# A change to a kernel

A Trainium2 kernel in Tile for eight cores. Each change is traced through the code before it is run; then its result is given, and at the end why.

## The inputs

From the reference program:

~~~python
D_MODEL = 1024
BATCH = 1
SEQ = 256
DEPTH = 2
N_HYB = (DEPTH + 1) // 2
N_REC = DEPTH // 2
NORM_EPS = 1e-6
CONV_K = 4
D_FF = 2816
D_SSM = D_MODEL
SSM_HEAD_DIM = 64
SSM_HEADS = D_SSM // SSM_HEAD_DIM
SSM_GROUPS = 2
SSM_STATE = 128
SSM_CONV_DIM = D_SSM + 2 * SSM_GROUPS * SSM_STATE
SSD_CHUNK = 128
FOX_HEAD_DIM = 128
FOX_HEADS = 8
D_FOX = FOX_HEADS * FOX_HEAD_DIM
Q_BLOCK = 128
HYB_IN = D_SSM + SSM_CONV_DIM + SSM_HEADS + 3 * D_FOX + FOX_HEADS
D_RNN = D_MODEL
RNN_BLOCKS = 8
RNN_BLOCK = D_RNN // RNN_BLOCKS
RG_LRU_C = 8.0
kernel_name = "hybrid_ssd_fox_rglru_macaron_sandwich"
~~~

The reference program's inputs, by name, type and shape, before any split over the cores:

~~~text
x: bfloat16 [1, 256, 1024]
norm_g: bfloat16 [2, 6, 1024]
ffn_w_in: bfloat16 [2, 2, 1024, 5632]
ffn_w_out: bfloat16 [2, 2, 2816, 1024]
hyb_w_in: bfloat16 [1, 1024, 5656]
ssm_conv_w: bfloat16 [1, 4, 1536]
ssm_conv_b: bfloat16 [1, 1536]
ssm_dt_bias: bfloat16 [1, 16]
ssm_a_log: bfloat16 [1, 16]
ssm_d: bfloat16 [1, 16]
ssm_norm_g: bfloat16 [1, 1024]
fox_b_f: bfloat16 [1, 8]
hyb_w_out: bfloat16 [1, 2048, 1024]
rec_w_in: bfloat16 [1, 1024, 2048]
rec_conv_w: bfloat16 [1, 4, 1024]
rec_conv_b: bfloat16 [1, 1024]
rec_w_a: bfloat16 [1, 8, 128, 128]
rec_b_a: bfloat16 [1, 1024]
rec_w_x: bfloat16 [1, 8, 128, 128]
rec_b_x: bfloat16 [1, 1024]
rec_lambda: bfloat16 [1, 1024]
rec_w_out: bfloat16 [1, 1024, 1024]
~~~

## The kernel

This version passes the check below. Parts that the changes do not touch are left out, as marked.

~~~python
import contextlib
import numpy as np
import concourse.bass as bass
from concourse import mybir
BF = mybir.dt.bfloat16
I32 = mybir.dt.int32
F32 = mybir.dt.float32
ALU = mybir.AluOpType
ACT = mybir.ActivationFunctionType
AX = mybir.AxisListType
ALL = ("core_a", "core_b", "hbm")
P = 128
NC = 8
NT = 128
TS = NT // NC
D = 1024
DC = 8
# ... lines 18 to 38 left out
def kernel(tc, ins, outs):
# ... lines 40 to 69 left out
    with (
        tc.sbuf_pool(name="wts", bufs=1) as W,
        tc.sbuf_pool(name="per", bufs=1) as S,
        tc.sbuf_pool(name="wk", bufs=2) as K,
        tc.psum_pool(name="ps", bufs=1) as PS,
    ):
        def st(shape, dt, name):
            return S.tile(shape, dt, name=name)
        one_buf = {"junk", "L1", "M1", "seg", "bc", "vt"}
        shared_tag = {"aa": "zc", "tta": "zz", "d1": "gmk", "ix": "gcx", "uu": "y2", "thr": "L", "x2": "sgx", "x3": "y1",
                      "hr": "ysm", "xc": "sqy", "sw": "lg", "dr": "sqy"}
        def kt(shape, dt, name, bufs=None):
            return K.tile(shape, dt, name=name, tag=shared_tag.get(name, name), bufs=1 if name in one_buf and name not in shared_tag else bufs)
        def mm_t(dt=F32, n=512, tag="mm", bufs=3):
            return PS.tile([P, n], dt, name=tag, tag=tag, bufs=bufs)
        xtok = [st([P, D], BF, f"xtok{h}") for h in range(2)]
        cbt = st([P, 528], BF, "cbt")
        gst = st([96, P], BF, "gst")
        xown = st([2 * TS, D], BF, "xown")
        nc.scalar.preload_act_table_set("natural_log_exp_and_others")
        nc.sync.dma_start(out=xtok[0][:], in_=ins["x"][0, 0:P, :])
# ... lines 91 to 96 stand in the diff
        nc.gpsimd.dma_start(out=pst[60:61, :], in_=ins["ssm_norm_g"][:, :])
        pid_s = nc.sync.partition_id()
        ident = cbt[:, 0:128]
        ones = cbt[:, 128:256]
        maskU = cbt[:, 256:384]
        sel = cbt[:, 384:400]
        win = {}
        wout = {}
        for i in range(2):
            win[i] = W.tile([P, DC, 2, FP], BF, name=f"win{i}")
            nc.vector.memset(win[i][:, :, :, FF:FP], 0.0)
            wout[i] = W.tile([P, 3, D], BF, name=f"wout{i}")
            nc.vector.memset(wout[i][96:128, 2, :], 0.0)
        todo = []
        def queue_load(dst, src, first):
            todo.append((dst, src, first))
        def load_now(n):
            for _ in range(n):
                dst, src, _f = todo.pop(0)()
                nc.sync.dma_start(out=dst, in_=src)
        def load_after(gate, n):
            for _ in range(n):
                dst, src, first = todo.pop(0)()
                nc.gpsimd.tensor_copy(out=first, in_=gate)
                nc.sync.dma_start(out=dst, in_=src)
        def queue_ffn(i):
            l, j = divmod(i, 2)
            src = ins["ffn_w_in"][l, j].rearrange("(c p) f -> p c f", p=P)
            wsrc = ins["ffn_w_out"][l, j]
# ... lines 126 to 131 left out
            def lout(k):
                if k == 0:
                    if i > 1:
                        wout[i] = wout[i - 2]
                o = wout[i]
                if k == 0:
                    return o[:, 0:2, :], wsrc[0:256, :].rearrange("(m p) f -> p m f", p=P), o[0:1, 0, 0:1]
                return o[0:96, 2, :], wsrc[256:352, :], o[0:1, 2, 0:1]
            todo.extend([lambda: lin(0), lambda: lin(1), lambda: lout(0), lambda: lout(1)])
        queue_ffn(0)
# ... lines 142 to 149 stand in the diff
        pstr = st([8, P], BF, "pstr")
        hs = st([P, 2], BF, "hs")
        nc.gpsimd.dma_start(out=hs[:], in_=ins["ssm_a_log"][0].partition_broadcast(P))
        bst = st([3, 1], BF, "bst")
        nc.gpsimd.dma_start(out=bst[0:2, :], in_=ins["ssm_dt_bias"][0].rearrange("(a b) -> a b", b=1))
        nc.gpsimd.dma_start(out=bst[2:3, :], in_=ins["fox_b_f"][0].rearrange("(a b) -> a b", b=1))
        nc.sync.dma_start(out=pstr[0:4, :], in_=ins["rec_conv_w"][0])
        for j, n in enumerate(("rec_conv_b", "rec_b_a", "rec_b_x", "rec_lambda")):
            nc.sync.dma_start(out=pstr[4 + j:5 + j, :], in_=ins[n][:, :])
        dsk = st([P, 1], BF, "dsk")
        for j in range(2):
            nc.gpsimd.dma_start(out=dsk[64 * j:64 * j + 64, :], in_=ins["ssm_d"][0, j:j + 1].partition_broadcast(64))
        cft = st([P, 259], F32, "cft")
        nc.sync.dma_start(out=cft[:], in_=cf_d[:, :])
        negm = cft[:, 0:128]
        gmask = cbt[:, 400:528]
        c3t = st([3, 516], F32, "c3t")
        nc.sync.dma_start(out=c3t[:], in_=c3_d[:, :])
        hw = ins["hyb_w_in"][0].rearrange("(c p) f -> p c f", p=P)
        hwin = W.tile([P, DC, 7, P], BF, name="hwin")
        wdf = W.tile([P, DC, 3], BF, name="wdf")
        nc.sync.dma_start(out=wdf[:, :, 0:2], in_=hw[:, :, bass.ds(pid_s * 2 + 2560, 2)])
        nc.sync.dma_start(out=wdf[:, :, 2:3], in_=hw[:, :, bass.ds(pid_s + 5648, 1)])
        hwout = W.tile([P, 2, D], BF, name="hwout")
        def simple(dst, src, first):
            todo.append(lambda: (dst, src, first))
# ... lines 176 to 180 left out
        for j in range(2):
            simple(hwout[:, j, :], ins["hyb_w_out"][0, bass.ds(pid_s * P + 1024 * j, P), :], hwout[0:1, j, 0:1])
# ... lines 183 to 185 left out
        rsrc = ins["rec_w_in"][0].rearrange("(c p) f -> p c f", p=P)
# ... lines 187 to 189 left out
        simple(rwa[:, 0, :], ins["rec_w_a"][0, 0], rwa[0:1, 0, 0:1])
        simple(rwa[:, 1, :], ins["rec_w_x"][0, 0], rwa[0:1, 1, 0:1])
        rwout = W.tile([P, D], BF, name="rwout")
        simple(rwout[:], ins["rec_w_out"][0], rwout[0:1, 0:1])
        queue_ffn(3)
        release = {
# ... lines 196 to 200 left out
        NS = 6
        snd = [[st([P, D + 2 * s], BF, f"snd{s}_{h}") for h in range(2)] for s in range(2)]
        rcv = [[st([P, D + 2 if s == 1 else D], BF, f"rcv{s}_{h}") for h in range(2)] for s in range(NS)]
        rcvF = [st([P, D], BF, f"rcvF{h}") for h in range(2)]
        agr = [[st([P, NC, P], BF, f"agr{s}_{h}") for h in range(2)] for s in range(NS - 1)]
        fin = [st([P, D], BF, f"fin{h}") for h in range(2)]
        shared = [t[:] for r in rcv for t in r] + [t[:] for r in agr for t in r] + [t[:] for t in fin] + [t[:] for t in rcvF]
        with tc.collective(replica_groups=[list(range(8))], shared_outs=shared, sems=4 * NS + 2) as cc:
            sem_i = [0]
            def exch(dst, src, **pat):
                s = cc.sems[sem_i[0]]
                sem_i[0] += 1
                inc = cc.remote_dma_broadcast_einops(dst, src, remote_sem=s, **pat)
                cc.wait_inc(s, inc, acquire=[dst])
# ... lines 215 to 220 left out
            def lut(**kw):
                with tc.issue_after(phase["ld"].ins) if phase["ld"] else contextlib.nullcontext():
                    phase["ops"].append(nc.scalar.activation(**kw))
            def new_phase(name):
                with contextlib.ExitStack() as stack:
                    for i in phase["ops"][-16:]:
                        stack.enter_context(tc.issue_after(i.ins))
                    phase["ld"] = nc.scalar.preload_act_table_set(name)
                phase["ops"] = []
            def newton_rsqrt(dst, v, y, t):
                hs_ = (slice(0, P // 2), slice(P // 2, P))
                nc.vector.tensor_scalar(out=y[:].bitcast(I32), in0=v[:].bitcast(I32), scalar1=-0.5, scalar2=1597463007.0, op0=ALU.mult, op1=ALU.add)
# ... lines 233 to 239 left out
            def warm(gate, n):
# ... lines 241 to 244 left out
            def gain_setup():
# ... lines 246 to 248 left out
            def gain_half():
                for l in range(2):
                    for j in (1, 5):
                        n = l * 6 + j
                        nc.vector.tensor_scalar(out=gT[:, n, :], in0=gT[:, n, :], scalar1=0.5, scalar2=None, op0=ALU.mult)
# ... lines 254 to 258 left out
            def x0_stat(h):
                junk = snd[0][h]
                ssum = kt([P, 1], F32, "ssum")
                if h == 0:
                    nc.scalar.activation(out=junk[:], in_=xtok[h][:], func=ACT.Square, accum_out=ssum[:])
                else:
                    nc.vector.scalar_tensor_tensor(out=junk[:], in0=xtok[h][:], scalar=1.0, in1=xtok[h][:], op0=ALU.mult, op1=ALU.mult, accum_out=ssum[:])
                r = kt([P, 1], F32, "r0")
                nc.scalar.activation(out=r[:], in_=ssum[:], func=ACT.Ln, scale=1.0 / D, bias=epsc[:])
                nc.scalar.activation(out=r[:], in_=r[:], func=ACT.Exp, scale=-0.5)
                dr = kt([P, P], BF, "dr")
                nc.vector.tensor_scalar(out=dr[:], in0=ident, scalar1=r[:], scalar2=None, op0=ALU.mult)
                x0_dr.append(dr)
            def x0_norm(h):
                dr = x0_dr[h]
                xt = st([P, DC, P], BF, f"xn0_{h}")
                xps = [mm_t(tag="y", bufs=2) for _ in range(2)] if h == 0 else [mm_t(tag=g, bufs=1) for g in ("yr", "ss2")]
                for c in range(DC):
                    nc.tensor.matmul(xps[c // 4][:, (c % 4) * P:(c % 4 + 1) * P], xtok[h][:, c * P:(c + 1) * P], dr[:], start=True, stop=True)
                nc.vector.tensor_tensor(out=xt[:, 0:4, :], in0=xps[0][:].rearrange("p (c t) -> p c t", c=4),
                                        in1=gT[:, 0, 0:4].unsqueeze(2).to_broadcast([P, 4, P]), op=ALU.mult)
                for c in (4, 5):
                    nc.scalar.activation(out=xt[:, c, :], in_=xps[1][:, (c - 4) * P:(c - 3) * P], func=ACT.Copy, scale=gT[:, 0, c:c + 1])
                nc.vector.tensor_tensor(out=xt[:, 6:8, :], in0=xps[1][:, 2 * P:4 * P].rearrange("p (c t) -> p c t", c=2),
                                        in1=gT[:, 0, 6:8].unsqueeze(2).to_broadcast([P, 2, P]), op=ALU.mult)
                xn0.append(xt)
# ... lines 285 to 305 left out
            def send(s, h, ys, copy0=nc.vector.tensor_copy):
                o = snd[s % 2][h]
                e0 = copy0(out=o[:, 0:512], in_=ys[0][:])
                e1 = nc.scalar.copy(out=o[:, 512:1024], in_=ys[1][:])
# ... lines 310 to 312 left out
            def ffn_pre(s, i, h):
                xin = act_in(s, h)
# ... lines 315 to 330 left out
                def silu(m):
                    gs = kt([P, P], F32, "h1", bufs=3)
# ... lines 333 to 377 left out
            def post(s, h, gpost, gnext, gnn):
# ... lines 379 to 389 left out
                yr = PS.tile([P, DC, TS], F32, name="yr", tag="yr", bufs=1)
# ... lines 391 to 423 left out
                if last:
# ... lines 425 to 429 left out
                    ob = snd[0][h][0:TS, :]
                    nc.vector.tensor_copy(out=ob[:, 0:512], in_=tps[0][:])
                    nc.scalar.copy(out=ob[:, 512:1024], in_=tps[1][:])
                    exch(fin[h][:], ob, repeat="R a f -> S (R a) f")
# ... lines 434 to 436 left out
                s2 = PS.tile([P, 3, TS], F32, name="s2", tag="ss2", bufs=1)
                for c in range(DC):
                    nc.tensor.matmul(s2[:].rearrange("p k t -> p (k t)"), ones, k[:, c, :, :].rearrange("p k t -> p (k t)"), start=(c == 0), stop=(c == DC - 1))
# ... lines 440 to 443 left out
                nc.vector.tensor_reduce(out=v2[:], in_=q[:].rearrange("p k t -> p t k"), axis=AX.X, op=ALU.add)
                xn = kt([P, DC, TS], F32, f"xres{h}", bufs=2)
                nc.vector.tensor_tensor(out=xn[:], in0=t[:], in1=x[:], op=ALU.add)
                r2 = kt([P, TS], F32, "r2")
                lut(out=r2[:], in_=v2[:], func=ACT.Ln, scale=1.0 / D, bias=epsc[:])
# ... lines 449 to 452 left out
                lut(out=r2[:], in_=r2[:], func=ACT.Exp, scale=-0.5)
                xb = kt([P, DC, TS], BF, "xb")
                nc.vector.tensor_tensor(out=xb[:], in0=t1[:], in1=r2[:].unsqueeze(1).to_broadcast([P, DC, TS]), op=ALU.mult)
                exch(agr[s][h][:], xb[:].rearrange("p c t -> p (c t)"), repeat="R p f -> S p R f")
                load_after(xb[0:1, 0, 0:1], release.get((s, "g", h), 0))
# ... lines 458 to 463 left out
            Xp = acol = b3 = cbuf = dcol = dgr = dgs = pT = ph = pps = rbuf = cl5 = pR = None
            def mixer_setup():
                nonlocal Xp, cbuf, dgs, pT, pps, rbuf
                pps = PS.tile([P, 16], F32, name="pps", tag="y", bufs=2)
                nc.tensor.matmul(pps[:], pst[:], psel[:], start=True, stop=True)
                pT = st([P, 16], F32, "pT")
                nc.vector.tensor_copy(out=pT[:], in_=pps[:])
                dgs = st([P, 15, P], BF, "dgs")
                for j in range(15):
                    nc.vector.tensor_scalar(out=dgs[:, j, :], in0=ident, scalar1=pT[:, j:j + 1], scalar2=None, op0=ALU.mult)
                cbuf = st([P, 3, 3 + 2 * P], BF, "cbuf")
                nc.vector.memset(cbuf[:, :, 0:3], 0.0)
                rbuf = st([P, 3 + 2 * P], BF, "rbuf")
                nc.vector.memset(rbuf[:, 0:3], 0.0)
                Xp = [st([P, 2, P], BF, f"Xp{h}") for h in range(2)]
                for h in range(2):
                    nc.vector.memset(Xp[h][:], 0.0)
            def mixer_setup2():
                nonlocal acol, b3, dcol
                b3 = st([3, 1], F32, "b3")
                nc.vector.tensor_tensor(out=b3[:], in0=bst[:], in1=c3t[:, 387:388], op=ALU.mult)
                nc.vector.tensor_tensor(out=wdf[:], in0=wdf[:], in1=cft[:, 256:259].unsqueeze(1).to_broadcast([P, DC, 3]), op=ALU.mult)
                acol = st([P, 2], F32, "acol")
                nc.scalar.activation(out=acol[:], in_=hs[:], func=ACT.Exp)
                nc.vector.tensor_scalar(out=acol[:], in0=acol[:], scalar1=-1.0, scalar2=None, op0=ALU.mult)
                dcol = st([P, 1], F32, "dcol")
                nc.vector.tensor_copy(out=dcol[:], in_=dsk[:])
            def rec_setup():
                nonlocal dgr, cl5, pR, ph
                ppr = PS.tile([P, 8], BF, name="ppr", tag="y", bufs=2)
                nc.tensor.transpose(ppr[:], pstr[:], ident[0:8, 0:8])
# ... lines 495 to 499 left out
                for j in range(5):
                    nc.vector.tensor_scalar(out=dgr[:, j, :], in0=ident, scalar1=pR[:, j:j + 1], scalar2=None, op0=ALU.mult)
                lb = st([P, 3], F32, "lb")
                nc.scalar.activation(out=lb[:, 0:1], in_=pR[:, 7:8], func=ACT.Abs)
                nc.scalar.activation(out=lb[:, 0:1], in_=lb[:, 0:1], func=ACT.Exp, scale=-1.0)
                nc.scalar.activation(out=lb[:, 0:1], in_=lb[:, 0:1], func=ACT.Ln, bias=1.0)
                nc.vector.tensor_scalar(out=lb[:, 1:2], in0=pR[:, 7:8], scalar1=-1.0, scalar2=0.0, op0=ALU.mult, op1=ALU.max)
                nc.vector.tensor_tensor(out=lb[:, 2:3], in0=lb[:, 0:1], in1=lb[:, 1:2], op=ALU.add)
                cl5 = st([P, 2], F32, "cl5")
                nc.vector.tensor_scalar(out=cl5[:, 0:1], in0=lb[:, 2:3], scalar1=-4.0, scalar2=None, op0=ALU.mult)
                nc.vector.tensor_scalar(out=cl5[:, 1:2], in0=lb[:, 2:3], scalar1=4.0, scalar2=None, op0=ALU.mult)
            sx = [st([P, 3, P], BF, f"sx{h}") for h in range(2)]
            qk = [st([P, 2, P], BF, f"qk{h}") for h in range(2)]
            vn = [st([P, P], BF, f"vn{h}") for h in range(2)]
            cols = [st([P, 6], F32, f"cols{h}") for h in range(2)]
            last0 = st([P, 3], F32, "last0")
            kb1 = st([P, 2 * P], F32, "kb1")
            kb0 = st([P, P], F32, "kb0")
            sndF = xtok
            sndS = snd[1]
# ... lines 520 to 525 stand in the diff
                def conv(o, j):
# ... lines 527 to 706 stand in the diff
                ps = mm_t()
                def proj(j):
                    for c in range(DC):
                        nc.tensor.matmul(ps[:, j * P:(j + 1) * P], rwin[:, c, j, :], xin(c), start=(c == 0), stop=(c == DC - 1))
                proj(1)
                t0 = h * P
                nc.scalar.copy(out=rbuf[:, 3 + t0:3 + t0 + P], in_=ps[:, P:2 * P])
                yield
                pc = mm_t()
                for k in range(4):
                    nc.tensor.matmul(pc[:, 0:P], dgr[:, k, :], rbuf[:, t0 + k:t0 + k + P], start=(k == 0), stop=False)
                nc.tensor.matmul(pc[:, 0:P], dgr[:, 4, :], ones, start=False, stop=True)
                xc = kt([P, P], BF, "xc")
                nc.scalar.copy(out=xc[:], in_=pc[:, 0:P])
# ... lines 721 to 729 left out
                def gate_in():
                    proj(0)
                    nc.scalar.copy(out=gsb[:], in_=ps[:, 0:P])
                    nc.scalar.activation(out=x2[:], in_=ps[:, 0:P], func=ACT.Square)
                    nc.gpsimd.tensor_scalar(out=x2[:], in0=x2[:], scalar1=0.044715, scalar2=1.0, op0=ALU.mult, op1=ALU.add)
                    nc.gpsimd.tensor_tensor(out=x3[:], in0=x2[:], in1=gsb[:], op=ALU.mult)
                def gates():
                    pg = mm_t()
                    for j in range(2):
                        nc.tensor.matmul(pg[:, j * P:(j + 1) * P], rwa[:, j, :], xc[:], start=True, stop=True)
                    lut(out=th[:, 0, :], in_=pg[:, 0:P], func=ACT.Tanh, scale=0.5, bias=ph[:, 5:6])
                    lut(out=th[:, 1, :], in_=pg[:, P:2 * P], func=ACT.Tanh, scale=0.5, bias=ph[:, 6:7])
                    lut(out=tt[:], in_=th[:, 0, :], func=ACT.Tanh, scale=cl5[:, 1:2], bias=cl5[:, 1:2])
                    lut(out=a[:], in_=th[:, 0, :], func=ACT.Exp, scale=cl5[:, 0:1], bias=cl5[:, 0:1])
                    nc.gpsimd.tensor_scalar(out=ix[:], in0=th[:, 1, :], scalar1=1.0, scalar2=None, op0=ALU.add)
                    nc.gpsimd.tensor_tensor(out=ix[:], in0=ix[:], in1=xc[:], op=ALU.mult)
                    nc.gpsimd.tensor_tensor(out=ix[:], in0=ix[:], in1=tt[:], op=ALU.mult)
                if h == 0:
# ... lines 748 to 750 left out
                    lut(out=tg[:], in_=x3[:], func=ACT.Tanh, scale=float(np.sqrt(2.0 / np.pi)))
                    yield
                else:
# ... lines 754 to 757 left out
                    lut(out=tg[:], in_=x3[:], func=ACT.Tanh, scale=float(np.sqrt(2.0 / np.pi)))
                d1 = kt([P, P], F32, "d1")
                nc.vector.scalar_tensor_tensor(out=d1[:], in0=tt[:], scalar=1.0, in1=tt[:], op0=ALU.add, op1=ALU.mult)
# ... lines 761 to 767 left out
                nc.gpsimd.tensor_scalar(out=tg[:], in0=tg[:], scalar1=1.0, scalar2=None, op0=ALU.add)
                nc.gpsimd.tensor_tensor(out=g2[:], in0=tg[:], in1=gsb[:], op=ALU.mult)
                nc.vector.tensor_tensor_scan(out=hsc[h][:], data0=a[:], data1=uu[:], initial=(0.0 if h == 0 else hsc[0][:, P - 1:P]), op0=ALU.mult, op1=ALU.add)
                hr = kt([P, P], BF, "hr")
                nc.vector.scalar_tensor_tensor(out=hr[:], in0=hsc[h][:], scalar=float(0.25 * np.sqrt(2.0)), in1=g2[:], op0=ALU.mult, op1=ALU.mult)
                yield
                ys = [mm_t(tag="y", bufs=2) for _ in range(2)]
                for n in range(2):
                    nc.tensor.matmul(ys[n][:], hr[:], rwout[:, n * 512:(n + 1) * 512], start=True, stop=True)
                send(s, h, ys, nc.vector.tensor_copy if h else nc.scalar.copy)
                yield
            gains = [((0, 1), (0, 2)), ((0, 3), (0, 4)), ((0, 5), (1, 0)), ((1, 1), (1, 2)), ((1, 3), (1, 4)), ((1, 5), None)]
            def post_gen(s, h):
                gp, gn = gains[s]
                return post(s, h, gp, gn, gains[s + 1][1] if s + 1 < len(gains) else None)
            def pre_gen(s, h):
                if s == 1:
                    return hyb_pre(s, h)
                if s == 4:
                    return rec_pre(s, h)
# ... lines 788 to 794 stand in the diff
            def low(fn):
                def go():
                    with tc.high_priority(offset=-250):
                        fn()
                return go
            def after_send(fn):
                def go():
                    with contextlib.ExitStack() as stack:
                        for i in pin:
                            stack.enter_context(tc.issue_after(i.ins))
                        fn()
# ... lines 806 to 817 stand in the diff
                ffn + "B*3 w2 a b*3 w2 b",
            ]
            manual = mybir.EngineType.DVE, mybir.EngineType.Activation, mybir.EngineType.Pool
            with tc.manual_schedule(engines={mybir.EngineType.PE}):
                prev = None
                for s in range(6):
                    streams = {"A": pre_gen(s, 0), "B": pre_gen(s, 1), "a": post_gen(s, 0), "b": post_gen(s, 1), "z": prev}
# ... lines 825 to 829 stand in the diff
~~~

## The check

Each version is built for the chip and then run in the instruction-level simulator with its race detector on. The run must end, and the outputs must be finite and agree with the reference within bounds. A version can fail by a data race, a semaphore race, a deadlock, NaN or inf, wrong values, a read of memory that it has not written, or a refusal by the build. The simulator fills memory that was never written with NaN and refuses most reads of bytes that still belong to an earlier tile. Tile gives a tile its slot at its first write; tiles of one tag take their slots in the order in which the code first writes them, while other ready work may be reordered; a deadlock over slots is found when the kernel is built.

## Change 1, to the kernel above

~~~diff
--- before.py
+++ after.py
@@ -91,6 +91,8 @@
         nc.sync.dma_start(out=cbt[:], in_=cb_d[:, :])
         nc.sync.dma_start(out=gst[:], in_=ins["norm_g"].rearrange("l j (c d) -> (l j c) d", d=P))
         pst = st([61, P], BF, "pst")
+        nc.sync.dma_start(out=pst[0:48, :], in_=ins["ssm_conv_w"][0].rearrange("k (j p) -> (k j) p", p=P))
+        nc.sync.dma_start(out=pst[48:60, :], in_=ins["ssm_conv_b"][0].rearrange("(j p) -> j p", p=P))
         pid_g = nc.gpsimd.partition_id()
         psel = st([61, 16], BF, "psel")
         nc.gpsimd.dma_start(out=psel[:], in_=sel_d[bass.ds(pid_g, 1)].rearrange("g r n -> (g r) n"))
@@ -142,8 +144,6 @@
         load_now(2)
         nc.sync.dma_start(out=xtok[1][:], in_=ins["x"][0, P:2 * P, :])
         load_now(2)
-        nc.sync.dma_start(out=pst[0:48, :], in_=ins["ssm_conv_w"][0].rearrange("k (j p) -> (k j) p", p=P))
-        nc.sync.dma_start(out=pst[48:60, :], in_=ins["ssm_conv_b"][0].rearrange("(j p) -> j p", p=P))
         for h in range(2):
             nc.sync.dma_start(out=xown[h * TS:(h + 1) * TS, :], in_=ins["x"][0, bass.ds(pid_s * TS + h * P, TS), :])
         grp = pid_s // 4
@@ -520,6 +520,16 @@
             def hyb_pre(s, h):
                 xin = act_in(s, h)
                 t0 = h * P
+                nk = (h + 1) * P
+                cl = cols[h]
+                kb = kb1 if h else kb0
+                T = {}
+                def tmp(name, shape, dt=F32, **kw):
+                    T[name] = kt(shape, dt, name, **kw)
+                    return T[name]
+                def ptile(key, tag, shape=(P, 512), dt=F32):
+                    T[key] = PS.tile(list(shape), dt, name=key, tag=tag, bufs={"mm": 3, "y": 2}.get(tag, 1))
+                    return T[key]
                 def proj(o, j):
                     for c in range(DC):
                         nc.tensor.matmul(o, hwin[:, c, j, :], xin(c), start=(c == 0), stop=(c == DC - 1))
@@ -527,180 +537,179 @@
                     for k in range(4):
                         nc.tensor.matmul(o, dgs[:, 4 * j + k, :], cbuf[:, j, t0 + k:t0 + k + P], start=(k == 0), stop=False)
                     nc.tensor.matmul(o, dgs[:, 12 + j, :], ones, start=False, stop=True)
-                p1 = mm_t()
-                for j in (1, 2):
-                    proj(p1[:, j * P:(j + 1) * P], j)
-                    if j == 1:
-                        yield
-                nc.scalar.copy(out=cbuf[:, 1:3, 3 + t0:3 + t0 + P], in_=p1[:, P:3 * P].rearrange("p (j t) -> p j t", j=2))
-                yield
-                p1x = PS.tile([P, P], F32, name="p1x", tag="y", bufs=2)
-                proj(p1x[:], 0)
-                nc.vector.tensor_copy(out=cbuf[:, 0, 3 + t0:3 + t0 + P], in_=p1x[:])
-                load_after(cbuf[0:1, 0, 3 + t0:4 + t0], release.get((s, "x", h), 0))
-                yield
-                pd = PS.tile([3, P], F32, name="pd", tag="y", bufs=2)
-                for c in range(DC):
-                    nc.tensor.matmul(pd[:], wdf[:, c, :], xin(c), start=(c == 0), stop=(c == DC - 1))
-                dtx = kt([3, P], F32, "dtx")
-                nc.scalar.activation(out=dtx[:], in_=pd[:], func=ACT.Identity, bias=b3[:])
-                ab = kt([3, P], F32, "ab")
-                lut(out=ab[:], in_=dtx[:], func=ACT.Abs)
-                mx0 = kt([3, P], F32, "mx0")
-                nc.vector.tensor_scalar(out=mx0[:], in0=dtx[:], scalar1=0.0, scalar2=None, op0=ALU.max)
-                yield
-                p2 = mm_t()
-                proj(p2[:, 0:P], 4)
-                proj(p2[:, P:2 * P], 5)
-                lut(out=ab[:], in_=ab[:], func=ACT.Exp, scale=-1.0)
-                lut(out=ab[:], in_=ab[:], func=ACT.Ln, bias=1.0)
-                nc.vector.tensor_copy(out=qk[h][:].rearrange("p j t -> p (j t)"), in_=p2[:, 0:2 * P])
-                dt3 = kt([3, P], F32, "dt3")
-                nc.vector.tensor_tensor(out=dt3[:], in0=mx0[:], in1=ab[:], op=ALU.add)
-                yield
-                pcb = mm_t()
-                for j in range(3):
-                    conv(pcb[:, j * P:(j + 1) * P], j)
-                gcb = kt([P, 3 * P], F32, "gcb", bufs=1)
-                sgb = kt([P, 3 * P], F32, "sgb", bufs=1)
-                cum3 = kt([3, P], F32, "cum3")
-                nc.vector.tensor_scalar(out=gcb[:], in0=pcb[:, 0:3 * P], scalar1=-43.0, scalar2=None, op0=ALU.max)
-                nc.vector.tensor_tensor_scan(out=cum3[:], data0=c3t[:, 388:516], data1=dt3[:], initial=0.0, op0=ALU.mult, op1=ALU.add)
-                yield
-                lut(out=sgb[:], in_=gcb[:], func=ACT.Exp, scale=-1.0)
-                p3 = mm_t()
-                proj(p3[:, 0:P], 6)
-                proj(p3[:, P:2 * P], 3)
-                vt = kt([P, P], BF, "vt")
-                zc = kt([P, P], F32, "zc")
-                zz = kt([P, P], F32, "zz")
-                lut(out=sgb[:], in_=sgb[:], func=ACT.Ln, bias=1.0)
-                nc.scalar.copy(out=vt[:], in_=p3[:, 0:P])
-                nc.vector.tensor_scalar(out=zc[:], in0=p3[:, P:2 * P], scalar1=-43.0, scalar2=None, op0=ALU.max)
-                lut(out=sgb[:], in_=sgb[:], func=ACT.Exp, scale=-1.0)
-                lut(out=zz[:], in_=zc[:], func=ACT.Exp, scale=-1.0)
-                nc.vector.tensor_tensor(out=sx[h][:, 1:3, :].rearrange("p j t -> p (j t)"), in0=sgb[:, P:3 * P], in1=gcb[:, P:3 * P], op=ALU.mult)
-                nc.gpsimd.tensor_tensor(out=sx[h][:, 0, :], in0=sgb[:, 0:P], in1=gcb[:, 0:P], op=ALU.mult)
-                yield
-                pcum = mm_t()
-                for j in range(3):
-                    nc.tensor.matmul(pcum[:, j * P:(j + 1) * P], c3t[:, j * P:(j + 1) * P], cum3[:], start=True, stop=True)
-                pcol = PS.tile([P, 6], F32, name="pcol", tag="y", bufs=2)
-                nc.tensor.matmul(pcol[:, 0:3], cum3[:], c3t[:, 384:387], start=True, stop=True)
-                nc.tensor.matmul(pcol[:, 3:6], dt3[:], c3t[:, 384:387], start=True, stop=True)
-                cl = cols[h]
-                nk = (h + 1) * P
-                kb = kb1 if h else kb0
-                lut(out=zz[:], in_=zz[:], func=ACT.Ln, bias=1.0)
-                nc.scalar.copy(out=cl[:], in_=pcol[:])
-                if h == 0:
-                    nc.scalar.copy(out=kb1[:, 0:P], in_=pcum[:, 2 * P:3 * P])
-                else:
-                    bc = kt([P, 2], F32, "bc")
-                    nc.vector.tensor_tensor(out=bc[:], in0=last0[:, 0:2], in1=cols[0][:, 0:2], op=ALU.subtract)
-                    nc.vector.tensor_tensor(out=bc[:], in0=bc[:], in1=acol[:], op=ALU.mult)
-                seg = kt([P, 2, P], F32, "seg")
-                for j in range(2):
-                    nc.vector.tensor_scalar(out=seg[:, j, :], in0=pcum[:, j * P:(j + 1) * P], scalar1=cl[:, j:j + 1], scalar2=0.0, op0=ALU.subtract, op1=ALU.max)
-                lut(out=zz[:], in_=zz[:], func=ACT.Exp, scale=-1.0)
-                L = kt([P, 2, P], F32, "L")
-                for j in range(2):
-                    lut(out=L[:, j, :], in_=seg[:, j, :], func=ACT.Exp, scale=acol[:, j:j + 1])
-                if h == 0:
-                    nc.vector.tensor_tensor(out=kb[:, 0:P], in0=pcum[:, 2 * P:3 * P], in1=negm, op=ALU.add)
-                    nc.vector.tensor_copy(out=last0[:], in_=pcum[:].rearrange("p (j t) -> p j t", t=P)[:, 0:3, P - 1])
-                else:
-                    nc.vector.scalar_tensor_tensor(out=kb[:, P:2 * P], in0=pcum[:, 2 * P:3 * P], scalar=last0[:, 2:3], in1=negm, op0=ALU.add, op1=ALU.add)
-                    L1 = kt([P, 2, P], F32, "L1")
+                def f_B():
+                    proj(ptile("p1", "mm")[:, P:2 * P], 1)
+                def f_C():
+                    proj(T["p1"][:, 2 * P:3 * P], 2)
+                    nc.scalar.copy(out=cbuf[:, 1:3, 3 + t0:3 + t0 + P], in_=T["p1"][:, P:3 * P].rearrange("p (j t) -> p j t", j=2))
+                def f_x():
+                    p1x = ptile("p1x", "y", (P, P))
+                    proj(p1x[:], 0)
+                    nc.vector.tensor_copy(out=cbuf[:, 0, 3 + t0:3 + t0 + P], in_=p1x[:])
+                def f_pd():
+                    pd = ptile("pd", "y", (3, P))
+                    for c in range(DC):
+                        nc.tensor.matmul(pd[:], wdf[:, c, :], xin(c), start=(c == 0), stop=(c == DC - 1))
+                    dtx, ab, mx0 = tmp("dtx", [3, P]), tmp("ab", [3, P]), tmp("mx0", [3, P])
+                    nc.scalar.activation(out=dtx[:], in_=pd[:], func=ACT.Identity, bias=b3[:])
+                    lut(out=ab[:], in_=dtx[:], func=ACT.Abs)
+                    nc.vector.tensor_scalar(out=mx0[:], in0=dtx[:], scalar1=0.0, scalar2=None, op0=ALU.max)
+                def f_dt():
+                    ab = T["ab"]
+                    lut(out=ab[:], in_=ab[:], func=ACT.Exp, scale=-1.0)
+                    lut(out=ab[:], in_=ab[:], func=ACT.Ln, bias=1.0)
+                def f_cs():
+                    dt3, cum3 = tmp("dt3", [3, P]), tmp("cum3", [3, P])
+                    nc.vector.tensor_tensor(out=dt3[:], in0=T["mx0"][:], in1=T["ab"][:], op=ALU.add)
+                    nc.vector.tensor_tensor_scan(out=cum3[:], data0=c3t[:, 388:516], data1=dt3[:], initial=0.0, op0=ALU.mult, op1=ALU.add)
+                def f_q():
+                    proj(ptile("p2", "mm")[:, 0:P], 4)
+                def f_k():
+                    proj(T["p2"][:, P:2 * P], 5)
+                    nc.vector.tensor_copy(out=qk[h][:].rearrange("p j t -> p (j t)"), in_=T["p2"][:, 0:2 * P])
+                def f_conv():
+                    pcb = ptile("pcb", "mm")
+                    for j in range(3):
+                        conv(pcb[:, j * P:(j + 1) * P], j)
+                    gcb = tmp("gcb", [P, 3 * P], bufs=1)
+                    tmp("sgb", [P, 3 * P], bufs=1)
+                    nc.vector.tensor_scalar(out=gcb[:], in0=pcb[:, 0:3 * P], scalar1=-43.0, scalar2=None, op0=ALU.max)
+                def f_e1():
+                    lut(out=T["sgb"][:], in_=T["gcb"][:], func=ACT.Exp, scale=-1.0)
+                def f_e2():
+                    lut(out=T["sgb"][:], in_=T["sgb"][:], func=ACT.Ln, bias=1.0)
+                def f_e3():
+                    lut(out=T["sgb"][:], in_=T["sgb"][:], func=ACT.Exp, scale=-1.0)
+                def f_cum():
+                    pcum, pcol = ptile("pcum", "mm"), ptile("pcol", "y", (P, 6))
+                    cum3 = T["cum3"]
+                    nc.tensor.matmul(pcol[:, 0:3], cum3[:], c3t[:, 384:387], start=True, stop=True)
+                    nc.tensor.matmul(pcol[:, 3:6], T["dt3"][:], c3t[:, 384:387], start=True, stop=True)
+                    for j in range(3):
+                        nc.tensor.matmul(pcum[:, j * P:(j + 1) * P], c3t[:, j * P:(j + 1) * P], cum3[:], start=True, stop=True)
+                    nc.scalar.copy(out=cl[:], in_=pcol[:])
+                def f_kb():
+                    pcum = T["pcum"]
+                    if h == 0:
+                        nc.vector.tensor_tensor(out=kb[:, 0:P], in0=pcum[:, 2 * P:3 * P], in1=negm, op=ALU.add)
+                        nc.vector.tensor_copy(out=last0[:], in_=pcum[:].rearrange("p (j t) -> p j t", t=P)[:, 0:3, P - 1])
+                        nc.scalar.copy(out=kb1[:, 0:P], in_=pcum[:, 2 * P:3 * P])
+                    else:
+                        nc.vector.scalar_tensor_tensor(out=kb[:, P:2 * P], in0=pcum[:, 2 * P:3 * P], scalar=last0[:, 2:3], in1=negm, op0=ALU.add, op1=ALU.add)
+                def f_seg():
+                    if h == 1:
+                        bc = tmp("bc", [P, 2])
+                        nc.vector.tensor_tensor(out=bc[:], in0=last0[:, 0:2], in1=cols[0][:, 0:2], op=ALU.subtract)
+                        nc.vector.tensor_tensor(out=bc[:], in0=bc[:], in1=acol[:], op=ALU.mult)
+                    seg = tmp("seg", [P, 2, P])
                     for j in range(2):
-                        lut(out=L1[:, j, :], in_=pcum[:, j * P:(j + 1) * P], func=ACT.Exp, scale=acol[:, j:j + 1], bias=bc[:, j:j + 1])
-                nc.gpsimd.tensor_tensor(out=zz[:], in0=zz[:], in1=zc[:], op=ALU.mult)
-                nc.gpsimd.tensor_scalar(out=zc[:], in0=zz[:], scalar1=pT[:, 15:16], scalar2=None, op0=ALU.mult)
-                yield
-                pS = mm_t()
-                for b in range(h + 1):
-                    nc.tensor.matmul(pS[:, b * P:(b + 1) * P], qk[h][:, 0, :], qk[b][:, 1, :], start=True, stop=True)
-                pv = PS.tile([P, P], BF, name="pv", tag="y", bufs=2)
-                nc.tensor.transpose(pv[:], vt[:], ident)
-                nc.scalar.copy(out=vn[h][:], in_=pv[:])
-                lg = kt([P, 2, P], F32, "lg")[:].rearrange("p b t -> p (b t)")
-                nc.vector.scalar_tensor_tensor(out=lg[:, 0:nk], in0=pS[:, 0:nk], scalar=float(128 ** -0.5), in1=kb[:, 0:nk], op0=ALU.mult, op1=ALU.add)
-                yield
-                pg = mm_t()
-                for b in range(h + 1):
-                    nc.tensor.matmul(pg[:, b * P:(b + 1) * P], sx[b][:, 1, :], sx[h][:, 2, :], start=True, stop=True)
-                px = PS.tile([P, P], BF, name="px", tag="y", bufs=2)
-                nc.tensor.transpose(px[:], sx[h][:, 0, :], ident)
-                for j in range(2):
-                    nc.scalar.activation(out=Xp[h][:, j, 64 * j:64 * j + 64], in_=px[:, 64 * j:64 * j + 64], func=ACT.Copy, scale=cl[:, 3 + j:4 + j])
-                gmk = kt([P, P], F32, "gmk")
-                nc.vector.tensor_tensor(out=gmk[:], in0=pg[:, h * P:(h + 1) * P], in1=maskU, op=ALU.mult)
-                mx = kt([P, 1], F32, "mx")
-                nc.vector.tensor_reduce(out=mx[:], in_=lg[:, 0:nk], axis=AX.X, op=ALU.max, negate=True)
-                pe = kt([P, 2 * P], F32, "pe")
-                rs = kt([P, 1], F32, "rs")
-                lut(out=pe[:, 0:nk], in_=lg[:, 0:nk], func=ACT.Exp, bias=mx[:], accum_out=rs[:])
-                M = kt([P, 2, P], BF, "M")
-                nc.vector.tensor_tensor(out=M[:], in0=L[:], in1=gmk[:].unsqueeze(1).to_broadcast([P, 2, P]), op=ALU.mult)
-                Ms = []
-                if h == 1:
-                    M1 = kt([P, 2, P], BF, "M1")
-                    nc.vector.tensor_tensor(out=M1[:], in0=L1[:], in1=pg[:, 0:P].unsqueeze(1).to_broadcast([P, 2, P]), op=ALU.mult)
-                    Ms.append((0, M1))
-                Ms.append((h, M))
-                ri = kt([P, 1], F32, "ri")
-                nc.vector.reciprocal(out=ri[:], in_=rs[:])
-                pn = kt([P, 2 * P], BF, "pn")
-                nc.vector.tensor_scalar(out=pn[:, 0:nk], in0=pe[:, 0:nk], scalar1=ri[:], scalar2=None, op0=ALU.mult)
-                yield
-                py = PS.tile([P, P], F32, name="py", tag="y", bufs=2)
-                n = 0
-                for b, m in Ms:
+                        nc.vector.tensor_scalar(out=seg[:, j, :], in0=T["pcum"][:, j * P:(j + 1) * P], scalar1=cl[:, j:j + 1], scalar2=0.0, op0=ALU.subtract, op1=ALU.max)
+                def f_L():
+                    L = tmp("L", [P, 2, P])
                     for j in range(2):
-                        nc.tensor.matmul(py[:], Xp[b][:, j, :], m[:, j, :], start=(n == 0), stop=(n == 2 * len(Ms) - 1))
-                        n += 1
-                y1 = kt([P, P], F32, "y1")
-                nc.vector.scalar_tensor_tensor(out=y1[:], in0=sx[h][:, 0, :], scalar=dcol[:], in1=py[:], op0=ALU.mult, op1=ALU.add)
-                yield
-                pt = PS.tile([P, 2 * P], BF, name="pt", tag="y", bufs=2)
-                for b in range(h + 1):
-                    nc.tensor.transpose(pt[:, b * P:(b + 1) * P], pn[:, b * P:(b + 1) * P], ident)
-                pts = kt([P, 2 * P], BF, "pts")
-                nc.vector.tensor_copy(out=pts[:, 0:nk], in_=pt[:, 0:nk])
-                ysm = kt([P, P], BF, "ysm")
-                nc.vector.tensor_tensor(out=ysm[:], in0=y1[:], in1=zc[:], op=ALU.mult)
-                y2 = kt([P, P], F32, "y2")
-                nc.vector.tensor_tensor(out=y2[:], in0=y1[:], in1=zz[:], op=ALU.mult)
-                sqy = kt([P, P], BF, "sqy")
-                nc.scalar.activation(out=sqy[:], in_=y2[:], func=ACT.Square)
-                yield
-                po = PS.tile([P, P], F32, name="po", tag="y", bufs=2)
-                for b in range(h + 1):
-                    nc.tensor.matmul(po[:], vn[b][:], pts[:, b * P:(b + 1) * P], start=(b == 0), stop=(b == h))
-                ob = kt([P, P], BF, "obh")
-                nc.scalar.copy(out=ob[:], in_=po[:])
-                yield
-                pr = PS.tile([P, 1], F32, name="pr", tag="ss", bufs=1)
-                ysS = [mm_t(tag="y", bufs=2) for _ in range(2)]
-                for n in range(2):
-                    nc.tensor.matmul(ysS[n][:], ysm[:], hwout[:, 0, n * 512:(n + 1) * 512], start=True, stop=True)
-                nc.tensor.matmul(pr[:], sqy[:], ones[:, 0:1], start=True, stop=True)
-                o = sndS[h]
-                nc.vector.tensor_copy(out=o[:, D:D + 1], in_=pr[:])
-                nc.scalar.copy(out=o[:, 512:1024], in_=ysS[1][:])
-                nc.vector.tensor_copy(out=o[:, 0:512], in_=ysS[0][:])
-                nc.vector.tensor_tensor(out=o[:, D + 1:D + 2], in0=pr[:], in1=o[:, D:D + 1], op=ALU.subtract)
-                exch(rcv[s][h][:], o[:], rearrange="R (S a) f -> S (R a) f")
-                yield
-                ysF = [mm_t(tag="y", bufs=2) for _ in range(2)]
-                for n in range(2):
-                    nc.tensor.matmul(ysF[n][:], ob[:], hwout[:, 1, n * 512:(n + 1) * 512], start=True, stop=True)
-                oF = sndF[h]
-                nc.vector.tensor_copy(out=oF[:, 0:512], in_=ysF[0][:])
-                nc.scalar.copy(out=oF[:, 512:1024], in_=ysF[1][:])
-                exch(rcvF[h][:], oF[:], rearrange="R (S a) f -> S (R a) f")
-                load_after(oF[0:1, 0:1], release.get((s, "a", h), 0))
-                yield
+                        lut(out=L[:, j, :], in_=T["seg"][:, j, :], func=ACT.Exp, scale=acol[:, j:j + 1])
+                def f_L1():
+                    L1 = tmp("L1", [P, 2, P])
+                    for j in range(2):
+                        lut(out=L1[:, j, :], in_=T["pcum"][:, j * P:(j + 1) * P], func=ACT.Exp, scale=acol[:, j:j + 1], bias=T["bc"][:, j:j + 1])
+                def f_v():
+                    proj(ptile("p3", "y")[:, 0:P], 6)
+                    nc.scalar.copy(out=tmp("vt", [P, P], BF)[:], in_=T["p3"][:, 0:P])
+                def f_z():
+                    proj(T["p3"][:, P:2 * P], 3)
+                    nc.vector.tensor_scalar(out=tmp("zc", [P, P])[:], in0=T["p3"][:, P:2 * P], scalar1=-43.0, scalar2=None, op0=ALU.max)
+                def f_z1():
+                    lut(out=tmp("zz", [P, P])[:], in_=T["zc"][:], func=ACT.Exp, scale=-1.0)
+                def f_z2():
+                    lut(out=T["zz"][:], in_=T["zz"][:], func=ACT.Ln, bias=1.0)
+                def f_z3():
+                    zz = T["zz"]
+                    lut(out=zz[:], in_=zz[:], func=ACT.Exp, scale=-1.0)
+                    nc.gpsimd.tensor_tensor(out=zz[:], in0=zz[:], in1=T["zc"][:], op=ALU.mult)
+                def f_pv():
+                    pv = ptile("pv", "y", (P, P), BF)
+                    nc.tensor.transpose(pv[:], T["vt"][:], ident)
+                    nc.scalar.copy(out=vn[h][:], in_=pv[:])
+                def f_sx():
+                    sgb, gcb = T["sgb"], T["gcb"]
+                    nc.gpsimd.tensor_tensor(out=sx[h][:, 0, :], in0=sgb[:, 0:P], in1=gcb[:, 0:P], op=ALU.mult)
+                    nc.vector.tensor_tensor(out=sx[h][:, 1:3, :].rearrange("p j t -> p (j t)"), in0=sgb[:, P:3 * P], in1=gcb[:, P:3 * P], op=ALU.mult)
+                def f_S():
+                    pS = ptile("pS", "mm")
+                    for b in range(h + 1):
+                        nc.tensor.matmul(pS[:, b * P:(b + 1) * P], qk[h][:, 0, :], qk[b][:, 1, :], start=True, stop=True)
+                    lg = tmp("lg", [P, 2, P])[:].rearrange("p b t -> p (b t)")
+                    nc.vector.scalar_tensor_tensor(out=lg[:, 0:nk], in0=pS[:, 0:nk], scalar=float(128 ** -0.5), in1=kb[:, 0:nk], op0=ALU.mult, op1=ALU.add)
+                    nc.vector.tensor_reduce(out=tmp("mx", [P, 1])[:], in_=lg[:, 0:nk], axis=AX.X, op=ALU.max, negate=True)
+                def f_pe():
+                    pe, rs = tmp("pe", [P, 2 * P]), tmp("rs", [P, 1])
+                    lg = T["lg"][:].rearrange("p b t -> p (b t)")
+                    lut(out=pe[:, 0:nk], in_=lg[:, 0:nk], func=ACT.Exp, bias=T["mx"][:], accum_out=rs[:])
+                def f_pn():
+                    ri, pn = tmp("ri", [P, 1]), tmp("pn", [P, 2 * P], BF)
+                    nc.vector.reciprocal(out=ri[:], in_=T["rs"][:])
+                    nc.vector.tensor_scalar(out=pn[:, 0:nk], in0=T["pe"][:, 0:nk], scalar1=ri[:], scalar2=None, op0=ALU.mult)
+                def f_G():
+                    pg = ptile("pg", "mm")
+                    for b in range(h + 1):
+                        nc.tensor.matmul(pg[:, b * P:(b + 1) * P], sx[b][:, 1, :], sx[h][:, 2, :], start=True, stop=True)
+                    nc.vector.tensor_tensor(out=tmp("gmk", [P, P])[:], in0=pg[:, h * P:(h + 1) * P], in1=maskU, op=ALU.mult)
+                def f_px():
+                    px = ptile("px", "y", (P, P), BF)
+                    nc.tensor.transpose(px[:], sx[h][:, 0, :], ident)
+                    for j in range(2):
+                        nc.scalar.activation(out=Xp[h][:, j, 64 * j:64 * j + 64], in_=px[:, 64 * j:64 * j + 64], func=ACT.Copy, scale=cl[:, 3 + j:4 + j])
+                def f_M():
+                    nc.vector.tensor_tensor(out=tmp("M", [P, 2, P], BF)[:], in0=T["L"][:], in1=T["gmk"][:].unsqueeze(1).to_broadcast([P, 2, P]), op=ALU.mult)
+                def f_M1():
+                    nc.vector.tensor_tensor(out=tmp("M1", [P, 2, P], BF)[:], in0=T["L1"][:], in1=T["pg"][:, 0:P].unsqueeze(1).to_broadcast([P, 2, P]), op=ALU.mult)
+                def f_pt():
+                    pt = ptile("pt", "y", (P, 2 * P), BF)
+                    for b in range(h + 1):
+                        nc.tensor.transpose(pt[:, b * P:(b + 1) * P], T["pn"][:, b * P:(b + 1) * P], ident)
+                    nc.vector.tensor_copy(out=tmp("pts", [P, 2 * P], BF)[:, 0:nk], in_=pt[:, 0:nk])
+                def f_po():
+                    po = ptile("po", "y", (P, P))
+                    for b in range(h + 1):
+                        nc.tensor.matmul(po[:], vn[b][:], T["pts"][:, b * P:(b + 1) * P], start=(b == 0), stop=(b == h))
+                    nc.scalar.copy(out=tmp("obh", [P, P], BF)[:], in_=po[:])
+                def f_py():
+                    py = ptile("py", "y", (P, P))
+                    Ms = [(h, "M")] + ([(0, "M1")] if h else [])
+                    for b, m in Ms:
+                        for j in range(2):
+                            nc.tensor.matmul(py[:], Xp[b][:, j, :], T[m][:, j, :], start=(b == h and j == 0), stop=(m == Ms[-1][1] and j == 1))
+                    nc.vector.scalar_tensor_tensor(out=tmp("y1", [P, P])[:], in0=sx[h][:, 0, :], scalar=dcol[:], in1=py[:], op0=ALU.mult, op1=ALU.add)
+                def f_ysm():
+                    nc.vector.scalar_tensor_tensor(out=tmp("ysm", [P, P], BF)[:], in0=T["y1"][:], scalar=pT[:, 15:16], in1=T["zz"][:], op0=ALU.mult, op1=ALU.mult)
+                    nc.vector.tensor_tensor(out=tmp("y2", [P, P])[:], in0=T["y1"][:], in1=T["zz"][:], op=ALU.mult)
+                def f_sqy():
+                    nc.scalar.activation(out=tmp("sqy", [P, P], BF)[:], in_=T["y2"][:], func=ACT.Square)
+                def f_oF():
+                    ysF = [mm_t(), mm_t()] if h else [mm_t(tag=g, bufs=1) for g in ("yr", "ss2")]
+                    for n in range(2):
+                        nc.tensor.matmul(ysF[n][:], T["obh"][:], hwout[:, 1, n * 512:(n + 1) * 512], start=True, stop=True)
+                    oF = sndF[h]
+                    nc.vector.tensor_copy(out=oF[:, 0:512], in_=ysF[0][:])
+                    nc.scalar.copy(out=oF[:, 512:1024], in_=ysF[1][:])
+                    exch(rcvF[h][:], oF[:], rearrange="R (S a) f -> S (R a) f")
+                    if h == 0:
+                        load_after(oF[0:1, 0:1], release.get((s, "a", h), 0))
+                def f_oS():
+                    pr = ptile("pr", "ss", (P, 1))
+                    ysS = [mm_t(tag="y", bufs=2) for _ in range(2)]
+                    for n in range(2):
+                        nc.tensor.matmul(ysS[n][:], T["ysm"][:], hwout[:, 0, n * 512:(n + 1) * 512], start=True, stop=True)
+                    nc.tensor.matmul(pr[:], T["sqy"][:], ones[:, 0:1], start=True, stop=True)
+                    o = sndS[h]
+                    nc.vector.tensor_copy(out=o[:, D:D + 1], in_=pr[:])
+                    nc.scalar.copy(out=o[:, 512:1024], in_=ysS[1][:])
+                    nc.vector.tensor_copy(out=o[:, 0:512], in_=ysS[0][:])
+                    nc.vector.tensor_tensor(out=o[:, D + 1:D + 2], in0=pr[:], in1=o[:, D:D + 1], op=ALU.subtract)
+                    exch(rcv[s][h][:], o[:], rearrange="R (S a) f -> S (R a) f")
+                    if h == 1:
+                        load_after(o[0:1, 0:1], release.get((s, "a", h), 0))
+                return {k[2:]: f for k, f in locals().items() if k.startswith("f_")}
             hsc = [st([P, P], F32, f"hsc{h}") for h in range(2)]
             def rec_pre(s, h):
                 xin = act_in(s, h)
@@ -788,7 +797,9 @@
                 return ffn_pre(s, {0: 0, 2: 1, 3: 2, 5: 3}[s], h)
             def run(order, streams):
                 for t in " ".join(" ".join([t.split("*")[0]] * int(t.split("*")[1])) if "*" in t else t for t in order.split()).split():
-                    if t in calls:
+                    if "." in t:
+                        streams[t[0]][t[2:]]()
+                    elif t in calls:
                         calls[t]()
                     else:
                         next(streams[t])
@@ -806,12 +817,14 @@
                 return go
             calls = {"par2": after_send(mixer_setup2), "rec": low(rec_setup), "set0": lambda: new_phase("exp_and_others"), "set6": lambda: new_phase("natural_log_exp_and_others"), "own": after_send(own_setup), "w": lambda: warm(cbt[:, 0:128].unsqueeze(1).to_broadcast([P, 4, P]), 6),
                      "w2": lambda: warm(cbt[:, 0:128].unsqueeze(1).to_broadcast([P, 4, P]), 2),
-                     "gs": gain_setup, "x0A": lambda: (x0_stat(0), x0_norm(0), gain_half()), "sB": lambda: x0_stat(1), "x0B": lambda: x0_norm(1), "par": after_send(mixer_setup),
+                     "gs": gain_setup, "x0A": lambda: (x0_stat(0), x0_norm(0), gain_half()), "sB": lambda: x0_stat(1), "x0B": lambda: x0_norm(1), "par": low(mixer_setup),
                      "warm": lambda: warm(cbt[:, 0:128].unsqueeze(1).to_broadcast([P, 4, P]), 3)}
             ffn = "A z A z A z A A z A z A z A z A z A*2 B*5 a B B a B a "
             orders = [
-                "gs warm x0A w2 A*3 sB A*5 x0B A*3 own B*5 a B B a B a B a a B a par2 a*2 B w2 par",
-                "A z A z A z z A z z A z z A*3 B*2 A*2 B*3 A*2 B A*3 B*4 a a B a B a B a a B a B a a b w2",
+                "gs warm x0A w2 A*3 par sB A*5 x0B A*3 own B*5 a B B a B a B a a B a par2 a*2 B w2",
+                "A.B z A.pd z z A.C A.dt A.x z A.cs A.q z z A.conv z A.e1 A.k z A.v A.e2 A.cum A.z A.e3 A.kb A.z1 A.seg A.sx A.z2 A.L A.S A.z3 A.G A.px A.M A.pe A.pn A.pv "
+                "B.B B.pd A.py A.ysm B.C A.pt A.sqy B.dt A.po B.x A.oS B.q B.cs A.oF B.conv B.e1 B.k a B.cum B.kb B.S a B.e2 B.v a B.z a B.e3 a B.sx B.seg a B.z1 a B.L a B.z2 B.G a "
+                "B.z3 B.px B.M B.L1 B.M1 B.pe B.pn B.pv B.py B.ysm B.pt B.po B.sqy B.oS B.oF b w2",
                 ffn + "B a*2 B a*2 B a rec warm",
                 ffn + "B a*2 B a*2 B a warm",
                 "A z A z z A z*4 set0 A z A w B*4 A B set6 a B a*7 w warm",
@@ -825,5 +838,5 @@
                     with tc.manual_schedule(engines=set(manual)) if s > 0 else contextlib.nullcontext():
                         run(orders[s], streams)
                     prev = streams["b"]
-                    for k in "AB" + ("ab" if s == 5 else "a"):
+                    for k in ("" if s == 1 else "AB") + ("ab" if s == 5 else "a"):
                         assert next(streams[k], "end") == "end", (s, k)
~~~

### Trace

1. The diff, in order.
 - The two `pst` loads (rows 0:48 and 48:60) move up on the sync queue, to just after `pst = st([61, P], ...)`.
 - `hyb_pre` stops being a generator. It returns a dict of `f_*` closures sharing `T`, with `tmp` for SBUF tiles and `ptile` for PSUM tags "mm", "y", "ss".
 - The sandwich arithmetic is regrouped: `zc` is no longer rescaled, `py` sums M before M1, and `ysF` uses "yr"/"ss2" for h=0 and "mm" for h=1.
 - The "x" `load_after` goes, and the "a" `load_after` for h=1 moves into `f_oS`.
 - `run` accepts dotted names; `par` becomes `low(mixer_setup)` and is called early; order 1 is rewritten; the end assertion skips A and B for s=1.

2. `pst`. Rows 0:48, 48:60 and 60:61 are all loaded before `par` traces `matmul(pps[:], pst[:], psel[:])`, and `psel` is loaded just below. The tile exists before the moved lines. All 61 rows have a writer before the read.

3. Early `par`. `pps` takes a "y" slot after `x0_norm(0)` used both. Those two are read by the DVE and ACT operations of that same call, so they free without anything later. `pps` frees on the `pT` copy, which needs only the matmul. Low priority delays that copy; it adds no dependency. `cbuf`, `rbuf` and `Xp` memsets touch their own single tiles. The loss of `pin` edges removes an issue order only, since data edges remain.

4. Dispatch. For "A.B", `t[0]` is "A" and `t[2:]` is "B", giving `f_B`. In `{... for k, f in locals().items() ...}` the first iterable is evaluated in `hyb_pre`, so it holds the closures. "A.z" gives `f_z`, while a bare "z" still steps `prev`. Each name used has an `f_` definition. For A, everything but L1 and M1 is called once; for B, all are.

5. Generator counts. Old order 1 has z at 1+1+2+2+2 = 8; the new one has 1+2+1+2+1+1 = 8. Old a: 2+1+1+2+1+2 = 9; new a: after B.k, B.S, B.v, B.z, B.e3, B.seg, B.z1, B.L, B.G = 9. One b in both. The assertion on a holds as before.

6. Eager evaluation. Does `act_in(s, h)` now run before `post(0,1)` finishes tracing? Yes: both dicts are built before the first z. Its body is left out. The printed use is `xin(c)` inside each `proj`, evaluated late; all eight z steps precede B.B. On the printed lines that leaves the reads after the exchange.

7. Order of producers, stream A: B, pd, C, dt, x, cs, q, conv, e1, k, v, e2, cum, z, e3, kb, z1, seg, sx, z2, L, S, z3, G, px, M, pe, pn, pv, py, ysm, pt, sqy, po, oS, oF. `conv` follows C and x (all three `cbuf` rows). `cum` follows cs. S follows k and kb. G follows sx. M follows L and G, py follows px and M, po follows pv and pt.
 Stream B: kb needs `last0` from A.kb, long past; S follows k and kb; L1 follows seg (`bc`) and cum; M1 follows L1 and G; py follows px, M, M1. Every `T[...]` key is set before its lookup.

8. PSUM slots under the in-order schedule. Banks: mm 3 + y 2 + yr, ss, ss2 = 8. Tiles open across calls are p1 (B to C), p2 (q to k), pcum (cum to seg, or to L1 for B), pg (G to M1 for B), p3 (v to z).
 On A, p2 and pcb coexist, two mm; then pcum with pS or pg, two. On y, p3 is open when `pcol` comes: two of two, and `pcol` frees on the `cl` copy in the same call. On B, pcum and pg are open together, then both closed before `ysF` takes two mm. What `post` takes from mm or y between steps is mostly left out; `yr`, `ss2` printed there are its own. A.oF takes yr and ss2 after the last z and before the first a, and its copies release both. No printed slot waits on a later instruction.

9. One-buffer SBUF tags. gcb/sgb: A.sx precedes B.conv. seg: A.L precedes B.seg. vt: A.pv precedes B.v. `bc`, `L1`, `M1` are used by B alone. Two-buffer tags get one tile for each stream.

10. Accumulation flags. In `py` for h=1, `Ms` is [(1,"M"),(0,"M1")]: start only at b=1, j=0, stop only at M1, j=1. For h=0: start j=0, stop j=1. In p1, p2 and p3 a second group starts in a bank holding a finished one; the Trainium skill's PSUM page says the clear takes the bits and leaves the data, so the first columns survive. In p3, ACT reads columns 0:P while the PE writes P:2P of that bank: could they collide? Tile serializes same-bank accesses of two engines within a tensor, which orders the copy before A.z's matmuls.

11. Values. Old `ysm` = y1·(zz·pT15); new = (y1·pT15)·zz, the same product. `y2` still uses gated zz. `kb1[:, 0:P]` remains raw pcum. `mx` is still the negated maximum of lg before `pe`. The GpSimd operations left (zz, sx) have SBUF operands only; no vector instruction takes two PSUM tensors.

12. Exchanges. Two per half as before, so 26 semaphores still suffice, each used once, in one program order on every core. A.oS and A.oF precede the first a; B's precede b.

13. Loads. Does dropping `release.get((s, "x", h), 0)` leave entries in `todo`? The `release` dict's lines are left out and unchanged; `get` defaults to 0, and whether "x" keys exist for s=1 cannot be read. The "a" count is still taken once for each h, in the order h=0, h=1. For h=1 it now traces before B.oF reads `hwout`; the printed later loads target `rwa`, `rwout` and ffn tiles, not `hwout`. This stays an open, unseen point.

14. Forecast: no printed line shows a fault. The riskiest new access is the split p3 bank with `pcol` on the other y slot, closed by the same-bank ordering and the immediate `cl` copy. The remaining doubt lies in the unseen `release`, `act_in` and `post` lines; a pass is expected.

Verdict before the run: it passes the check (chance of passing: 75 in 100).

### Result

The version passed the check.

## Why change 1 passed

A near version read memory that it had not written, or went out of bounds:

~~~text
concourse.bass_interp.WorkerFailure: Worker process crashed during simulation: 1 (exit code 1), 7 (exit code 1)
Worker 1 raised RuntimeError: Attempt to read data for sbuf tensor kb1_215 (id: 72) accessed memory that's partially uninitialized
(The other workers' errors are in this exception's `raised`, and on stderr.)
~~~

From that version to this one:

~~~diff
--- before.py
+++ after.py
@@ -824,5 +824,5 @@
                 "gs warm x0A w2 A*3 par sB A*5 x0B A*3 own B*5 a B B a B a B a a B a par2 a*2 B w2",
                 "A.B z A.pd z z A.C A.dt A.x z A.cs A.q z z A.conv z A.e1 A.k z A.v A.e2 A.cum A.z A.e3 A.kb A.z1 A.seg A.sx A.z2 A.L A.S A.z3 A.G A.px A.M A.pe A.pn A.pv "
-                "B.B B.pd A.py A.ysm B.C A.pt A.sqy B.dt A.po B.x A.oS B.q B.cs A.oF B.conv B.e1 B.k a B.cum B.S a B.e2 B.v a B.z a B.e3 B.kb a B.sx B.seg a B.z1 a B.L a B.z2 B.G a "
+                "B.B B.pd A.py A.ysm B.C A.pt A.sqy B.dt A.po B.x A.oS B.q B.cs A.oF B.conv B.e1 B.k a B.cum B.kb B.S a B.e2 B.v a B.z a B.e3 a B.sx B.seg a B.z1 a B.L a B.z2 B.G a "
                 "B.z3 B.px B.M B.L1 B.M1 B.pe B.pn B.pv B.py B.ysm B.pt B.po B.sqy B.oS B.oF b w2",
                 ffn + "B a*2 B a*2 B a rec warm",
~~~

The break lay nearest in the order string of sandwich 1, since each closure's trace position now decides what it reads. For h = 1, `kb` is `kb1` and `nk` is 256. `f_S` reads `in1=kb[:, 0:nk]`. Columns 0:128 are written by A.kb (`out=kb1[:, 0:P]`), columns 128:256 only by B.kb (`out=kb[:, P:2 * P]`). The passing string has `B.cum B.kb B.S`, so all 256 columns are written before the read.

The near version had `B.cum B.S` and placed `B.kb` after `B.e3`. Its message names `kb1_215` as "partially uninitialized", which fits: one half came from A.kb, the other had no writer yet. The message does not name the reader, but the `scalar_tensor_tensor` in B.S is the only printed instruction that reads `kb1`.

The deciding rule: dependencies come from accesses already traced, so a read waits for no writer traced later. The message shows the unwritten read, and the code gives the order. `B.kb` itself is safe, as `last0` is written in A.kb, and `pcum` stays held until B.L1 reads it.

The trace in hindsight. Step 7 decided it: "S follows k and kb", the very pair that the near version reverses, though step 14 ranked the `p3` bank and `pcol` as the riskiest access instead. Step 8 is false in "then pcum with pS or pg, two" for A: A.seg is `pcum`'s last reader and precedes A.S and A.G, so that overlap belongs to B. Step 6 places the printed use of `xin(c)` only inside `proj`; `f_pd` calls it as well, but B.pd also follows all eight z steps, so the conclusion stands. The counts of 8 z, 9 a and 26 semaphores recount correctly. Steps 6, 8 and 13 leaned on left-out lines (`act_in`, `post`, `release`); the pass settles those doubts for this simulated build. No chip run is shown.

To carry over. When a generator is split into closures run from an order string, list for each persistent tile every slice's writer closure and check that it stands before the first reader in each stream, including slices that another stream writes.
